# Slot rotation of the MLP's Winograd operand sums and where its counter is reset

A Trainium2 kernel in Tile, reviewed for correctness before it was run.

## The reference

~~~python
import math
import jax, jax.numpy as jnp
from jax import lax
import numpy as np
D_MODEL = 2048
BATCH = 1
SEQ = 256
DEPTH = 2
N_MIXERS = 2
N_MLSTM = (DEPTH + 1) // 2
N_GDN = DEPTH // 2
CHUNK = 64
EPS = 1e-6
ML_H = 4
ML_DV = D_MODEL // ML_H
ML_DQK = ML_DV // 2
GATE_SOFTCAP = 15.0
GK_H = 16
GV_H = 32
GD_K = 128
GD_V = 128
CONV_K = 4
MEM_LEN = 256
XA_H = 4
XA_DH = 128
D_FF = 4 * D_MODEL
ML_SPLITS = np.cumsum([ML_H * ML_DQK, ML_H * ML_DQK, ML_H * ML_DV, ML_H * ML_DV, ML_H]).tolist()
ML_IN = 2 * ML_H * ML_DQK + 2 * ML_H * ML_DV + 2 * ML_H
GDN_QKV = 2 * GK_H * GD_K + GV_H * GD_V
GDN_SPLITS = np.cumsum([GDN_QKV, GV_H * GD_V, GV_H]).tolist()
GDN_IN = GDN_QKV + GV_H * GD_V + 2 * GV_H
kernel_name = "hybrid_mlstm_gdn_memxattn_sandwich"
def rms_norm(x, g):
    xf = x.astype(jnp.float32)
    y = xf * lax.rsqrt(jnp.mean(xf * xf, axis=-1, keepdims=True) + EPS)
    return (y * g.astype(jnp.float32)).astype(x.dtype)
def l2_norm(x):
    return x * lax.rsqrt(jnp.sum(x * x, axis=-1, keepdims=True) + EPS)
def to_chunks(t):
    b, s, h = t.shape[:3]
    t = t.reshape((b, s // CHUNK, CHUNK, h) + t.shape[3:])
    return t.transpose((1, 0, 3, 2) + tuple(range(4, t.ndim)))
def from_chunks(t):
    nc, b, h, l, d = t.shape
    return t.transpose(1, 0, 3, 2, 4).reshape(b, nc * l, h, d)
def causal_dwconv(x, w):
    k, c = w.shape
    return lax.conv_general_dilated(x, w[:, None, :].astype(x.dtype), window_strides=(1,),
                                    padding=[(k - 1, 0)], dimension_numbers=("NWC", "WIO", "NWC"),
                                    feature_group_count=c)
def mlstm_mixer(h, w_in, b_gates, head_g, w_out):
    B, S, _ = h.shape
    p = (h @ w_in).astype(jnp.float32)
    q, k, v, o, ig, fg = jnp.split(p, ML_SPLITS, axis=-1)
    q = q.reshape(B, S, ML_H, ML_DQK) * (ML_DQK ** -0.5)
    k = k.reshape(B, S, ML_H, ML_DQK)
    v = v.reshape(B, S, ML_H, ML_DV)
    bg = b_gates.astype(jnp.float32)
    ig = GATE_SOFTCAP * jnp.tanh((ig + bg[:ML_H]) / GATE_SOFTCAP)
    fg = GATE_SOFTCAP * jnp.tanh((fg + bg[ML_H:]) / GATE_SOFTCAP)
    logf = jax.nn.log_sigmoid(fg)
    qc, kc, vc = to_chunks(q), to_chunks(k), to_chunks(v)
    igc, lfc = to_chunks(ig), to_chunks(logf)
    bcum = jnp.cumsum(lfc, axis=-1)
    causal = jnp.tril(jnp.ones((CHUNK, CHUNK), dtype=bool))
    dmat = jnp.where(causal, bcum[..., :, None] - bcum[..., None, :] + igc[..., None, :], -jnp.inf)
    dmax = dmat.max(-1)
    b_end = bcum[..., -1]
    w_end = b_end[..., None] - bcum + igc
    w_end_max = w_end.max(-1)
    def step(carry, xs):
        C, n, m = carry
        q_, k_, v_, b_, dm, dmx, be, we, wem = xs
        inter = b_ + m[..., None]
        mt = jnp.maximum(inter, dmx)
        a_inter = jnp.exp(inter - mt)
        pm = jnp.einsum('bhtd,bhsd->bhts', q_, k_) * jnp.exp(dm - mt[..., None])
        num = a_inter[..., None] * jnp.einsum('bhtd,bhde->bhte', q_, C) + jnp.einsum('bhts,bhse->bhte', pm, v_)
        den = a_inter * jnp.einsum('bhtd,bhd->bht', q_, n) + pm.sum(-1)
        out = num / jnp.maximum(jnp.abs(den), jnp.exp(-mt))[..., None]
        m_new = jnp.maximum(be + m, wem)
        a_state = jnp.exp(be + m - m_new)
        wk = k_ * jnp.exp(we - m_new[..., None])[..., None]
        C = a_state[..., None, None] * C + jnp.einsum('bhsd,bhse->bhde', wk, v_)
        n = a_state[..., None] * n + wk.sum(-2)
        return (C, n, m_new), out
    init = (jnp.zeros((B, ML_H, ML_DQK, ML_DV), jnp.float32),
            jnp.zeros((B, ML_H, ML_DQK), jnp.float32),
            jnp.zeros((B, ML_H), jnp.float32))
    _, hc = lax.scan(step, init, (qc, kc, vc, bcum, dmat, dmax, b_end, w_end, w_end_max))
    hs = rms_norm(from_chunks(hc), head_g.reshape(ML_H, ML_DV))
    y = hs.reshape(B, S, ML_H * ML_DV) * jax.nn.sigmoid(o)
    return y.astype(h.dtype) @ w_out
def gdn_mixer(h, w_in, conv_w, a_log, dt_bias, norm_g, w_out):
    B, S, _ = h.shape
    p = h @ w_in
    qkv, z, bt, a = jnp.split(p, GDN_SPLITS, axis=-1)
    qkv = jax.nn.silu(causal_dwconv(qkv, conv_w)).astype(jnp.float32)
    q, k, v = jnp.split(qkv, [GK_H * GD_K, 2 * GK_H * GD_K], axis=-1)
    q = l2_norm(q.reshape(B, S, GK_H, GD_K)) * (GD_K ** -0.5)
    k = l2_norm(k.reshape(B, S, GK_H, GD_K))
    q = jnp.repeat(q, GV_H // GK_H, axis=2)
    k = jnp.repeat(k, GV_H // GK_H, axis=2)
    v = v.reshape(B, S, GV_H, GD_V)
    beta = jax.nn.sigmoid(bt.astype(jnp.float32))
    g = -jnp.exp(a_log.astype(jnp.float32)) * jax.nn.softplus(a.astype(jnp.float32) + dt_bias.astype(jnp.float32))
    qc, kc, vc = to_chunks(q), to_chunks(k), to_chunks(v)
    betac, gam = to_chunks(beta), jnp.cumsum(to_chunks(g), axis=-1)
    diff = gam[..., :, None] - gam[..., None, :]
    strict = jnp.tril(jnp.ones((CHUNK, CHUNK), dtype=bool), -1)
    causal = jnp.tril(jnp.ones((CHUNK, CHUNK), dtype=bool))
    kb = kc * betac[..., None]
    vb = vc * betac[..., None]
    A = jnp.einsum('...id,...jd->...ij', kb, kc) * jnp.exp(jnp.where(strict, diff, -jnp.inf))
    U = lax.linalg.triangular_solve(A, vb, left_side=True, lower=True, unit_diagonal=True)
    W = lax.linalg.triangular_solve(A, kb * jnp.exp(gam)[..., None], left_side=True, lower=True, unit_diagonal=True)
    Aqk = jnp.einsum('...id,...jd->...ij', qc, kc) * jnp.exp(jnp.where(causal, diff, -jnp.inf))
    qg = qc * jnp.exp(gam)[..., None]
    kd = kc * jnp.exp(gam[..., -1:] - gam)[..., None]
    dl = jnp.exp(gam[..., -1])
    def step(Sst, xs):
        u_, w_, qg_, kd_, aqk_, dl_ = xs
        vn = u_ - jnp.einsum('bhld,bhde->bhle', w_, Sst)
        o = jnp.einsum('bhld,bhde->bhle', qg_, Sst) + jnp.einsum('bhls,bhse->bhle', aqk_, vn)
        Sst = dl_[..., None, None] * Sst + jnp.einsum('bhld,bhle->bhde', kd_, vn)
        return Sst, o
    S0 = jnp.zeros((B, GV_H, GD_K, GD_V), jnp.float32)
    _, oc = lax.scan(step, S0, (U, W, qg, kd, Aqk, dl))
    o = rms_norm(from_chunks(oc), norm_g) * jax.nn.silu(z.astype(jnp.float32).reshape(B, S, GV_H, GD_V))
    return o.reshape(B, S, GV_H * GD_V).astype(h.dtype) @ w_out
def mem_cross_attn(h, k_m, v_m, w_q, w_o):
    B, S, _ = h.shape
    q = (h @ w_q).reshape(B, S, XA_H, XA_DH)
    s = jnp.einsum('bshd,bmhd->bhsm', q, k_m).astype(jnp.float32) * (XA_DH ** -0.5)
    pr = jax.nn.softmax(s, axis=-1).astype(h.dtype)
    o = jnp.einsum('bhsm,bmhd->bshd', pr, v_m).reshape(B, S, XA_H * XA_DH)
    return o @ w_o
def sq_relu_mlp(h, w_up, w_down):
    u = jax.nn.relu(h @ w_up)
    return (u * u) @ w_down
def setup_inputs(seed: int = 0) -> dict:
    key = jax.random.key(seed)
    ks = jax.random.split(key, 24)
    f32 = jnp.float32
    def nrm(k, shape, fan_in):
        return jax.random.normal(k, shape, f32) * (fan_in ** -0.5)
    def gain(k, shape):
        return 1.0 + 0.02 * jax.random.normal(k, shape, f32)
    dt = jnp.exp(jax.random.uniform(ks[20], (N_GDN, GV_H), f32) * (math.log(0.1) - math.log(0.001)) + math.log(0.001))
    return {
        "x": jax.random.normal(ks[0], (BATCH, SEQ, D_MODEL), f32),
        "mem": jax.random.normal(ks[1], (BATCH, MEM_LEN, D_MODEL), f32),
        "norm_g": gain(ks[2], (DEPTH, 6, D_MODEL)),
        "mem_norm_g": gain(ks[3], (D_MODEL,)),
        "w_mem_kv": nrm(ks[4], (D_MODEL, 2 * XA_H * XA_DH), D_MODEL),
        "w_xq": nrm(ks[5], (DEPTH, D_MODEL, XA_H * XA_DH), D_MODEL),
        "w_xo": nrm(ks[6], (DEPTH, XA_H * XA_DH, D_MODEL), XA_H * XA_DH),
        "w_up": nrm(ks[7], (DEPTH, D_MODEL, D_FF), D_MODEL),
        "w_down": nrm(ks[8], (DEPTH, D_FF, D_MODEL), D_FF),
        "mlstm_w_in": nrm(ks[9], (N_MLSTM, D_MODEL, ML_IN), D_MODEL),
        "mlstm_b_gates": jnp.concatenate([0.1 * jax.random.normal(ks[10], (N_MLSTM, ML_H), f32),
                                          3.0 + 3.0 * jax.random.uniform(ks[11], (N_MLSTM, ML_H), f32)], axis=-1),
        "mlstm_head_g": gain(ks[12], (N_MLSTM, ML_H * ML_DV)),
        "mlstm_w_out": nrm(ks[13], (N_MLSTM, ML_H * ML_DV, D_MODEL), ML_H * ML_DV),
        "gdn_w_in": nrm(ks[14], (N_GDN, D_MODEL, GDN_IN), D_MODEL),
        "gdn_conv_w": nrm(ks[15], (N_GDN, CONV_K, GDN_QKV), CONV_K),
        "gdn_a_log": jnp.log(jax.random.uniform(ks[16], (N_GDN, GV_H), f32, 1.0, 16.0)),
        "gdn_dt_bias": dt + jnp.log(-jnp.expm1(-dt)),
        "gdn_norm_g": gain(ks[17], (N_GDN, GD_V)),
        "gdn_w_out": nrm(ks[18], (N_GDN, GV_H * GD_V, D_MODEL), GV_H * GD_V),
    }
def reference(x, mem, norm_g, mem_norm_g, w_mem_kv, w_xq, w_xo, w_up, w_down,
              mlstm_w_in, mlstm_b_gates, mlstm_head_g, mlstm_w_out,
              gdn_w_in, gdn_conv_w, gdn_a_log, gdn_dt_bias, gdn_norm_g, gdn_w_out):
    B = mem.shape[0]
    kv = (rms_norm(mem, mem_norm_g) @ w_mem_kv).reshape(B, MEM_LEN, 2, XA_H, XA_DH)
    k_m, v_m = kv[:, :, 0], kv[:, :, 1]
    for i in range(DEPTH):
        g = norm_g[i]
        j = i // N_MIXERS
        h = rms_norm(x, g[0])
        if i % N_MIXERS == 0:
            mix = mlstm_mixer(h, mlstm_w_in[j], mlstm_b_gates[j], mlstm_head_g[j], mlstm_w_out[j])
        else:
            mix = gdn_mixer(h, gdn_w_in[j], gdn_conv_w[j], gdn_a_log[j], gdn_dt_bias[j], gdn_norm_g[j], gdn_w_out[j])
        x = x + rms_norm(mix, g[1])
        h = rms_norm(x, g[2])
        x = x + rms_norm(mem_cross_attn(h, k_m, v_m, w_xq[i], w_xo[i]), g[3])
        h = rms_norm(x, g[4])
        x = x + rms_norm(sq_relu_mlp(h, w_up[i], w_down[i]), g[5])
    return x
_drawn_inputs = setup_inputs
def setup_inputs(seed=0):
    import zlib
    import numpy as np
    out = dict(_drawn_inputs(seed))
    spreads = {}
    factors = {}
    for name, (base, spread) in spreads.items():
        noise = np.random.default_rng([zlib.crc32(name.encode()), seed]).standard_normal(out[name].shape)
        drawn = base * np.exp(spread * noise) if base else spread * noise
        out[name] = __import__('jax').numpy.asarray(drawn.astype(out[name].dtype))
    for name, factor in factors.items():
        out[name] = (out[name] * factor).astype(out[name].dtype)
    return out
~~~

## The kernel before

This version deadlocked:

~~~text
DeadlockException: Deadlock detected!
Tile g2_10816 (needed by I-10817, InstDMACopy from kernel.py::527) is waiting for a slot of tag 'gain' of pool 'tmp' (bufs=2); all of that tag's slots are held by g0_9961, g1_9963.
Tile s0_5264 (needed by I-5270, InstTensorCopy from kernel.py::960) is waiting for a slot of tag 's00' of pool 'mp' (bufs=1); all of that tag's slots are held by s0_5174.
Tile rawp109_5787 (needed by I-5788, InstDMACopy from kernel.py::56) is waiting for a slot of tag 'xs1' of pool 'const' (bufs=1); all of that tag's slots are held by rawp103_5578.
Tile tsum103_5583 (needed by I-5584, InstTensorTensor from kernel.py::67) is waiting for a slot of tag 'tsum' of pool 'mp' (bufs=1); all of that tag's slots are held by tsum100_5485.
Tile raw108_0_5768 (needed by I-5769, InstDMACopy from kernel.py::111) is waiting for a slot of tag 'raw' of pool 'wraw' (bufs=4); all of that tag's slots are held by raw102_0_5552, raw102_8_5554, raw105_0_5677, raw105_8_5679.
Tile hi101_5505 (needed by I-5507, InstTensorCopy from kernel.py::71) is waiting for a slot of tag 'hi' of pool 'whi' (bufs=3); all of that tag's slots are held by hi100_5483, hi97_5392, hi98_5414.
Tile ssum_5661 (needed by I-5665, InstTensorTensor from kernel.py::957) is waiting for a slot of tag 'ssum' (without tag= or offset=, a tile's tag is its name) of pool 'mp' (bufs=1); all of that tag's slots are held by ssum_5263.
[cut]
~~~

Parts that the change does not touch are left out, as marked.

~~~python
from contextlib import ExitStack
import concourse.bass as bass
from concourse import mybir
from concourse.masks import make_identity
from concourse._compat import with_exitstack
F32 = mybir.dt.float32
F32R = mybir.dt.float32r
AF = mybir.ActivationFunctionType
ALU = mybir.AluOpType
AX = mybir.AxisListType
PSUM = bass.MemoryType.PSUM
P = 128
T = 256
D = 2048
KB = D // P
UK = 4
UN = 512
EPS = 1e-6
ML_H, ML_DQK, ML_DV = 4, 256, 512
CAP = 15.0
GV_H, GK_H = 32, 16
GDN_QKV, GDN_Z = 8192, 4096
XA_H, XA_DH = 4, 128
D_FF = 8192
NQ = 8
FQ = D_FF // NQ
FK = FQ // P
FULL = (0, 2, 4)
URGENT = 200
COL_MEM, COL_HEAD, COL_GDN, COL_CONV = 192, 208, 224, 256
SOLVE_FROM = 6
class Weights:
    def __init__(self, tc, ctx, ahead, bufs):
        self.nc, self.tc = tc.nc, tc
        self.raw = ctx.enter_context(tc.tile_pool(name="wraw", bufs=bufs[0]))
        self.hi = ctx.enter_context(tc.tile_pool(name="whi", bufs=bufs[1]))
        self.lo = ctx.enter_context(tc.tile_pool(name="wlo", bufs=bufs[2]))
# ... lines 38 to 48 left out
    def begin_pair(self, key, src, part):
        nc, i = self.nc, self.done
        nf = 4 if part else 3
        if part == 0:
            self.n_pair += 1
            raw = self.rawp.tile([P, UK, UN], F32, tag=f"xs{self.n_pair % 2}", name=f"rawp{i}")
# ... lines 55 to 61 left out
        def split():
            ht = self.hi.tile([P, UK, UN], F32R, tag="hi", name=f"hi{i}")
            lt = self.lo.tile([P, UK, UN], F32R, tag="lo", name=f"lo{i}")
# ... lines 65 to 74 left out
            t = self.tsum.tile([P, UK, UN], F32, tag="tsum", name=f"tsum{i}")
# ... lines 76 to 86 left out
    def begin(self, place=None):
# ... lines 88 to 97 left out
        def take_tiles():
# ... lines 99 to 103 left out
            tiles.append(self.hi.tile([P, kb, un], F32R, tag="hi", name=f"hi{i}"))
            tiles.append(self.lo.tile([P, kb, un], F32R, tag="lo", name=f"lo{i}"))
# ... lines 106 to 108 left out
        for k0 in range(0, kb, hb):
            raw = self.raw.tile([P, hb, un], F32, tag="raw", name=f"raw{i}_{k0}")
# ... lines 111 to 150 left out
def trunk(ctx: ExitStack, tc, x, mem, norm_g, mem_norm_g, w_mem_kv, w_xq, w_xo, w_up, w_down,
# ... lines 152 to 154 left out
    V, S, G, PE = nc.vector, nc.scalar, nc.gpsimd, nc.tensor
    const = ctx.enter_context(tc.tile_pool(name="const", bufs=1))
    ws = Weights(tc, ctx, ahead=3, bufs=(4, 3, 3))
    ws.rawp = const
    acts = ctx.enter_context(tc.tile_pool(name="acts", bufs=1))
    tmp = ctx.enter_context(tc.tile_pool(name="tmp", bufs=2))
    small = ctx.enter_context(tc.tile_pool(name="small", bufs=2))
    ps = ctx.enter_context(tc.tile_pool(name="ps", bufs=1, space=PSUM))
# ... lines 163 to 198 left out
    ident = const.tile([P, P], F32, name="ident")
    make_identity(nc, ident)
    ones = const.tile([P, P], F32, name="ones")
    G.memset(ones, 1.0)
    warm = const.tile([P, 1], F32, name="warm")
    eps_t = const.tile([P, 1], F32, name="eps_t")
# ... lines 205 to 209 left out
    masks, tri_gt = const.tile([P, 2, P], F32, name="masks"), const.tile([P, P], F32, name="tri_gt")
    tri_lt, tri_le = mask(masks[:, 0, :], ALU.is_gt, 1), mask(masks[:, 1, :], ALU.is_ge, 1)
    mask(tri_gt, ALU.is_gt, -1)
    def behind(ins, *others):
        for o in others:
            tc.add_manual_dep(ins.ins, o.ins.name, mybir.DependencyInfo(
                mybir.DependencyClass.NoSync, mybir.DependencyReason.DATA), reason="issue order")
    cols = const.tile([P, 512], F32, name="cols")
    rows = acts.tile([P, 4, P], F32, tag="h15", name="rows")
    mrows = small.tile([KB, P], F32, tag="mrows", bufs=1, name="mrows")
# ... lines 220 to 222 left out
    bg = const.tile([P, 8], F32, name="bg")
# ... lines 224 to 229 left out
    def psum(name):
        return ps.tile([P, 512], F32, tag="ps", bufs=3, name=name)
    def acc(name):
        return ps.tile([P, 512], F32, tag="acc", bufs=5, name=name)
    def t256(name, bufs=4):
        return tmp.tile([P, T], F32, tag="t256", bufs=bufs, name=name)
# ... lines 236 to 249 left out
    class Rms:
        def __init__(self, name, n=4):
            self.ss, self.name, self.n = small.tile([P, 2, n], F32, tag=f"ss{n}{name}", name="ss" + name), name, n
        def add(self, src, t, c):
            if self.n == 4:
                junk = tmp.tile([P, 512], F32, tag="pair", bufs=3, name="junk")
            else:
                junk = acts.tile([P, 1024], F32, tag="y0", name="junk")
            return S.activation(junk, src, AF.Square, accum_out=self.ss[:, t, c : c + 1])
        def sums(self):
            r = small.tile([P, 2], F32, tag="s" + self.name, name="s" + self.name)
# ... lines 261 to 295 left out
    def extra_unit(tag, t0):
        def place(j):
            if not isinstance(tag, str):
                return [tag.tile([P, 384], F32R, name=f"xw{i}{j}") for i in range(2)]
            return [acts.tile([P, UN], F32R, tag=f"{tag}{t0 + 4 * i + j}", name=f"xw{tag}{i}{j}") for i in range(2)]
# ... lines 301 to 382 left out
    def prod_few(key, srcs):
# ... lines 384 to 388 left out
        two = small.tile([2 * n, n], F32, tag="two" + key, bufs=1, name="two" + key)
# ... lines 390 to 472 left out
    def new_x():
        return [const.tile([P, D], F32, tag=f"xs{t}", name=f"xs{t}") for t in range(2)]
# ... lines 475 to 491 left out
    def new_h(n=KB):
        return [acts.tile([P, 2 * T], F32R, tag=f"h{k}", name=f"h{k}") for k in range(n)]
    def new_u(n=KB):
        return [acts.tile([P, 2 * T], F32R, tag=f"u{k}", name=f"u{k}") for k in range(n)]
    def spread_sb(r, name):
        p_ = psum(name)
        spread(p_, r[:, 0:1], r[:, 1:2])
        b = acts.tile([P, T], F32, tag="rb", bufs=2, name="rb")
        S.copy(b, p_[:, 0:T])
        return b
    class Scales:
        def __init__(self, rstd, name):
            self.rstd, self.name, self.made = rstd, name, None
        def _make(self):
            if self.made is None:
                r = self.rstd()
                self.made = (r, spread_sb(r, self.name + "_rb"))
            return self.made
        tok = property(lambda self: self._make()[0])
        row = property(lambda self: self._make()[1])
    class Post:
        def __init__(self, l, s, nxt, bias=None, warm=False, early=False):
            self.l, self.s, self.nxt, self.bias, self.g, self.r = l, s, nxt, bias, {}, {}
            self.warm, self.added, self.last_a, self.last_v, self.first = warm, None, None, None, None
            self.y = [acts.tile([P, 2, 512], F32, tag=f"y{c}", name=f"y{c}") for c in range(4)]
# ... lines 517 to 520 left out
        def load_gain(self, ch):
            if self.early:
                self.g[ch] = acts.tile([P, 512], F32, tag=f"u{12 + ch}", name=f"g{ch}")
            else:
                self.g[ch] = tmp.tile([P, 512], F32, tag="gain", name=f"g{ch}")
# ... lines 526 to 530 left out
        def take(self, ch, t, a, plus=False):
# ... lines 532 to 538 left out
            if ch == 2:
                p_ = self.pre[t] = small.tile([P, 1], F32, tag=f"pre{t}", name="pre")
# ... lines 541 to 543 left out
            if ch == 3:
                r = self.r[t] = small.tile([P, 1], F32, tag=f"rpost{t}", name="rpost")
# ... lines 546 to 549 left out
                if not self.nxt:
                    self.y3[t] = tmp.tile([P, 512], F32, tag="pair", bufs=3, name="y3")
# ... lines 552 to 577 left out
        def half(self, ch, t):
# ... lines 579 to 581 left out
            for i in (0, 2, 1, 3):
                kb = ch * 4 + i
                if t == 0:
                    self.h[kb] = acts.tile([P, 2 * T], F32R, tag=f"h{kb}", name=f"h{kb}")
# ... lines 586 to 589 left out
        def both(self, ch):
            self.h[ch * 4 : ch * 4 + 4] = [acts.tile([P, 2 * T], F32R, tag=f"h{kb}", name=f"h{kb}")
# ... lines 592 to 644 left out
    kv = kv_stack.enter_context(tc.tile_pool(name="kv", bufs=1))
    kmT = kv.tile([P, XA_H, T], F32, name="kmT")
    vm = kv.tile([P, 2, 512], F32, name="vm")
    mtok = [acts.tile([P, 2, 512], F32, tag=f"y{c}", name=f"mtok{c}") for c in range(4)]
# ... lines 649 to 724 left out
    h0 += [acts.tile([P, 2 * T], F32R, tag="h15", name="h15")]
# ... lines 726 to 749 left out
    def mlstm(sc, h, rms, before):
        rs = Scales(rms.rstd, "ml")
        qk = [acts.tile([P, 2, T], F32, tag=f"u{f}", name=f"qk{f}") for f in range(8)]
# ... lines 753 to 760 left out
        gz = small.tile([P, 2, 8], F32, tag="gz", name="gz")
# ... lines 762 to 764 left out
        th = small.tile([P, 2, 8], F32, tag="gz2", name="th")
        S.activation(th, gz, AF.Tanh, scale=1.0 / CAP)
        ig, e, u, um, lf = (small.tile([P, 2, 4], F32, tag=f"mg{i}", name=f"mg{i}") for i in range(5))
# ... lines 768 to 776 left out
        for hd in range(ML_H):
            l0 = sc.tile([P, T], F32, tag="l0", name="l0")
            l1 = sc.tile([P, P], F32, tag="l1", name="l1")
# ... lines 780 to 787 left out
            dm = sc.tile([P, 3, P], F32, tag="dm", name="dm")
# ... lines 789 to 792 left out
            sp = psum("sp")
            for blk, st, tt in ((0, 0, 0), (1, 1, 1), (2, 0, 1)):
                for f in range(2):
                    PE.matmul(sp[:, blk * P : (blk + 1) * P], qk[hd * 2 + f][:, 1, st * P : (st + 1) * P],
                              qk[hd * 2 + f][:, 0, tt * P : (tt + 1) * P], start=(blk == 0 and f == 0),
                              stop=(f == 1), skip_group_check=True)
            pm_ = sc.tile([P, 3, P], F32, tag="pm", bufs=4, name="pm")
            V.tensor_tensor(pm_, sp[:, 0:384].rearrange("p (b t) -> p b t", b=3), dm, ALU.mult)
            pm.append(pm_)
        dp = psum("dp")
        for hd in range(ML_H):
            for t, blks in ((0, (0,)), (1, (2, 1))):
                for i, b in enumerate(blks):
                    c = (hd * 2 + t) * 2
                    PE.matmul(dp[:, c : c + 2], pm[hd][:, b, :], ones[:, 0:2], start=(i == 0), stop=(i == len(blks) - 1))
        rd = sc.tile([P, 8], F32, tag="rd", bufs=1, name="rd")
        nd = sc.tile([P, 8], F32, tag="nd", bufs=1, name="nd")
        V.tensor_scalar(rd, dp[:, 0:16:2], 1.0, None, ALU.max)
        V.tensor_scalar(nd, dp[:, 0:16:2], -1.0, None, ALU.mult)
        V.tensor_tensor(rd, rd, nd, ALU.max)
        V.reciprocal(rd, rd)
        vs = {}
        num = [acts.tile([P, 4, T], F32, tag=f"y{k}", name=f"num{k}") for k in range(4)]
        def head_out(hd):
            hs = sc.tile([P, T], F32, tag="hs", name="hs")
            v = vs[hd]
            for f in range(4):
                c = f * P
                np_ = psum("np")
                PE.matmul(np_[:, 0:T], v[:, 0, c : c + P], pm[hd][:, 0:3:2, :], start=True, stop=False,
                          skip_group_check=True)
                PE.matmul(np_[:, P:T], v[:, 1, c : c + P], pm[hd][:, 1, :], start=False, stop=True,
                          skip_group_check=True)
                S.copy(num[hd][:, f, :], np_[:, 0:T])
                add_square(hs, num[hd][:, f, :], f == 0, V)
            cb = sc.tile([P, 2], F32, tag="cb", name="cb")
            rd_ = rd[:, hd * 2 : hd * 2 + 2]
            V.tensor_tensor(cb, token_sums([hs], "hs"), rd_, ALU.mult)
            V.tensor_tensor(cb, cb, rd_, ALU.mult)
            rsqrt(cb, cb, 1.0 / ML_DV, eps_t)
            V.tensor_tensor(cb, cb, rd_, ALU.mult)
            cp = psum("cp")
            spread(cp, cb[:, 0:1], cb[:, 1:2])
            for f in range(4):
                c = COL_HEAD + hd * 4 + f
                V.scalar_tensor_tensor(num[hd][:, f, :], num[hd][:, f, :], cols[:, c : c + 1], cp[:, 0:T],
                                       ALU.mult, ALU.mult)
        def ev_v(c, t, a):
            if t == 0:
                vs[c] = sc.tile([P, 2, 512], F32, tag="v", name="v")
            S.activation(vs[c][:, t, :], a, AF.Copy, scale=rs.tok[:, t : t + 1])
            if t == 1:
                head_out(c)
        prod_tok("v", h, 4, ev_v)
        y = new_u()
        def ev_o(f, a):
            d = join(a, "o")
            V.tensor_tensor(d, d, rs.row, ALU.mult)
            S.activation(d, d, AF.Sigmoid)
            V.tensor_tensor(d, d, num[f // 4][:, f % 4, :], ALU.mult)
            split_into(y[f], d)
        prod_feat("o", h, KB, ev_o)
        return y, Post(0, 1, (0, 2))
    def out_proj(key, y, post, free, plus=False, more=None):
        post.more = more
        prod_tok(key, y, 4, lambda ch, t, a: post.take(ch, t, a, plus), post=post, free=free)
        return post.advance()
    def cross(sc, l, lead):
        h, rms = lead.h, lead.x_rms
        rs = small.tile([P, 2], F32, tag="rs", name="rs")
        kmT = sc.tile([P, XA_H, T], F32, bufs=1, name="kmT")
        nc.gpsimd.dma_start(kmT.rearrange("p h m -> p (h m)"), km_d)
        vm = sc.tile([P, 2, 512], F32, bufs=1, name="vm")
        nc.gpsimd.dma_start(vm.rearrange("p m d -> p (m d)"), vm_d)
        prs, sums, soft, then = [], [], [], {}
        def scales(c):
            if c == 3:
                rt = rms.rstd()
                V.tensor_scalar(rs, rt, XA_DH ** -0.5, None, ALU.mult)
                S.activation(warm, rt[:, 0:1], AF.Exp)
        def ev_q(f, b):
            qT = sc.tile([P, T], F32, tag="xq", name="xq")
            join(b, "xq", dst=qT)
            sp = psum("xs")
            for t in range(2):
                m = PE.matmul(sp[:, t * T : (t + 1) * T], qT[:, t * P : (t + 1) * P], kmT[:, f, :], start=True, stop=True)
            then[4 * f + 2] = [m]
            mx = small.tile([P, 2], F32, tag="mx", name="mx")
            V.tensor_reduce(mx, sp.rearrange("p (t m) -> p t m", t=2), AX.X, ALU.max)
            V.scalar_tensor_tensor(mx, mx, -1.0, rs, ALU.mult, ALU.mult)
            pr = sc.tile([P, 2, T], F32, tag="pr", bufs=4, name="pr")
            sm = small.tile([P, 2], F32, tag="sm", name="sm")
            for t in range(2):
                a = S.activation(pr[:, t, :], sp[:, t * T : (t + 1) * T], AF.Exp, bias=mx[:, t : t + 1],
                                 scale=rs[:, t : t + 1], accum_out=sm[:, t : t + 1])
            sums.append(sm)
            V.reciprocal(sm, sm)
            for t in range(2):
                v = V.tensor_scalar(pr[:, t, :], pr[:, t, :], sm[:, t : t + 1], None, ALU.mult)
            prs.append(pr)
            soft.append((a, v))
        prod_feat("xq", h, XA_H - 1, ev_q, before=scales, lead=lead)
        o = new_u(XA_H)
        def attend(f):
            tp = psum("xt")
            for m in range(2):
                for t in range(2):
                    PE.transpose(tp[:, m * T + t * P : m * T + (t + 1) * P], prs[f][:, t, m * P : (m + 1) * P], ident)
            prT = sc.tile([P, 2, T], F32, tag="prT", name="prT")
            S.copy(prT, tp.rearrange("p (m t) -> p m t", m=2))
            op = psum("xop")
            for m in range(2):
                PE.matmul(op[:, 0:T], vm[:, m, f * P : (f + 1) * P], prT[:, m, :], start=(m == 0), stop=(m == 1))
            return split_into(o[f], op[:, 0:T])
        done = [attend(f) for f in range(XA_H - 1)]
        prod_tall("xq", h, 1, lambda f, a: ev_q(XA_H - 1, a), ahead=1, then=then)
        for halves, others in ((lead.units[1][1:], soft[0]), (ws.begin(), done[1])):
            for half in halves:
                for ins, other in zip(half(), others):
                    behind(ins, other)
        attend(XA_H - 1)
        S.sqrt(warm, sums[-1][:, 0:1])
        return out_proj("xo", o, Post(l, 3, (l, 4), warm=True, early=True), (("h", 8), ("u", 4)))
    def mlp_bias(rms):
        s2 = small.tile([P, 2], F32, tag="s2", name="s2")
        V.tensor_scalar(s2, rms.sums(), 1.0 / D, EPS, ALU.mult, ALU.add)
        V.scalar_tensor_tensor(s2, s2, EPS, s2, ALU.mult, ALU.mult)
        return s2
    class Half:
        made, late = 0, []
        def __init__(self, mp, par, combine):
            self.mp, self.combine, self.forms = mp, combine, []
            self.u = [acts.tile([P, 2 * T], F32R, tag=f"u{par * FK + k}", name=f"u{par * FK + k}") for k in range(FK)]
        def evac(self, f, b):
            if f % 4 == 0:
                self.full = self.mp.tile([P, 4, T], F32, tag="u32", bufs=2, name="u32")
            full, h_ = self.full[:, f % 4, :], t256("h_up")
            with tc.high_priority(offset=URGENT):
                S.copy(full, b.t[:, 0:T])
                a = S.copy(h_, b.t[:, T:])
            nc.gpsimd.dma_start(full, h_, accum_op=ALU.add)
            Half.flush(a)
            Half.late.append((self, f, self.full))
        @classmethod
        def flush(cls, other=None):
            for half, f, all_ in cls.late:
                full = all_[:, f % 4, :]
                a = S.activation(full, full, AF.Relu)
                if other:
                    behind(a, other)
                S.activation(full, full, AF.Square)
                split_into(half.u[f], full)
                if half.combine and f % 4 == 3:
                    half.combos(f // 4, all_)
            cls.late = []
        def combos(self, half, all_):
            a = all_.rearrange("p (j i) (t x) -> p j i t x", j=2, t=2)
            (a11, a21), (a12, a22) = ([a[:, :, i, t, :] for t in range(2)] for i in range(2))
            s_ = self.mp.tile([P, 4, 2, P], F32, tag="ssum", name="ssum")
            i = self.made % 3
            h_, l_ = (acts.tile([P, 4, 2, P], F32R, tag=f"y{2 + n}", name=f"s{n}") if i == 2 else
                      self.mp.tile([P, 4, 2, P], F32R, tag=f"s{n}{i}", name=f"s{n}") for n in range(2))
            Half.made += 1
            V.tensor_tensor(s_[:, 0], a21, a22, ALU.add)
            V.tensor_tensor(s_[:, 2], a11, a21, ALU.subtract)
            V.tensor_tensor(s_[:, 1], s_[:, 0], a11, ALU.subtract)
            V.tensor_tensor(s_[:, 3], a12, s_[:, 1], ALU.subtract)
            S.copy(h_, s_)
            V.tensor_tensor(l_, s_, h_, ALU.subtract)
            self.forms.append((h_, l_))
        def form(self, i, j):
            h_, l_ = self.forms[j // 2]
            return h_[:, i, j % 2, :], l_[:, i, j % 2, :]
        def block(self, k, t):
            u = self.u[k]
            return u[:, t * P : (t + 1) * P], u[:, T + t * P : T + (t + 1) * P]
    def mlp(l, lead):
        mp_stack = ExitStack()
        mp = ws.tsum = mp_stack.enter_context(tc.tile_pool(name="mp", bufs=1))
        h = lead.h
        cur = Half(mp, 0, True)
        def first_evac(f, b):
            cur.evac(f, b)
            if f == 3:
                for t in range(2):
                    S.copy(xt[t][:1, 0:1], xt[t][:1, 0:1])
                park()
        prod_feat("up", h, FK, first_evac, lead=lead)
        Half.made = 0
        sums_d = tc.dram_tile([15, P, 512], F32, name="sums_d")
        post, kept = None, None
        def store(i, n, st, first):
            nc.gpsimd.dma_start(sums_d[i : i + n].rearrange("a p n -> p a n"), st, **({} if first else dict(accum_op=ALU.add)))
        def keep(i, tiles, first, tag=None):
            n = len(tiles)
            if tag:
                st = acts.tile([P, 2, 512], F32, tag=tag, name="kept")
            else:
                st = tmp.tile([P, 1, 512], F32, tag="pair", bufs=3, name="kept")
            for q, b in enumerate(tiles):
                S.copy(st[:, q, :], b)
            store(i, n, st, first)
        def keep_group(g, banks, part, first):
            if kept:
                for i in ((0, 1, 2), (3, 4, 5, 6))[part]:
                    V.tensor_tensor(kept[i], banks[i], kept[i], ALU.add)
            elif part == 0:
                keep(7 * g, banks[:2], first, "y0")
                keep(7 * g + 2, banks[2:3], first)
            else:
                keep(7 * g + 3, banks[3:5], first, "y1")
                keep(7 * g + 5, banks[5:6], first)
                keep(7 * g + 6, banks[6:7], first)
        def fetch(g):
            c11, c21, c12, m5 = (post.y[2 * g + ch][:, t, :] for ch in range(2) for t in range(2))
            m1, m6, m7 = (tmp.tile([P, 512], F32, tag="pair", bufs=3, name=f"m{i}") for i in range(3))
            k_ = [m1, c11, c12, m5, m6, m7, c21]
            for i, d in enumerate(k_):
                nc.gpsimd.dma_start(d, sums_d[7 * g + i])
            return k_
        def combine(k_):
            m1, c11, c12, m5, m6, m7, c21 = k_
            for d, a, b, op in ((m6, m6, m1, ALU.add), (m7, m7, m6, ALU.add), (c11, c11, m1, ALU.add),
                                (c12, c12, m6, ALU.add), (c12, c12, m5, ALU.add), (m5, m5, m7, ALU.add),
                                (c21, m7, c21, ALU.subtract)):
                V.tensor_tensor(d, a, b, op)
        def keep_plain(ch, t, a, first):
            st = tmp.tile([P, 1, 512], F32, tag="pair", bufs=3, name="kept")
            if (ch, t) == (0, 1):
                S.activation(st[:, 0, :], a, AF.Copy, scale=-1.0)
            else:
                S.copy(st[:, 0, :], a)
            i = {(0, 0): 8, (1, 0): 9, (0, 1): 13, (1, 1): 14}[ch, t]
            store(i, 1, st, first and i == 14)
        for c in range(NQ - 1):
            nxt = Half(mp, (c + 1) % 2, c < NQ - 2)
            full, end = c in FULL, c == NQ - 2
            if end:
                post = Post(l, 5, (1, 0) if l == 0 else None)
                combine(fetch(1))
                d = post.y[3][:, 1, :]
                m = tmp.tile([P, 512], F32, tag="pair", bufs=3, name="m")
                nc.gpsimd.dma_start(m, sums_d[14])
                V.tensor_tensor(d, d, m, ALU.add)
                kept = fetch(0)
            for f in range(FK):
                hi, lo, nk, _ = ws.take("up")
                a = psum("up")
                for k in range(nk):
                    PE.matmul(a, hi[k], h[k][:, :], start=(k == 0), stop=False, skip_group_check=True)
                for k in range(nk):
                    PE.matmul(a[:, T:], lo[k], h[k][:, 0:T], start=False, stop=(k == nk - 1), skip_group_check=True)
                nxt.evac(f, Bank(a, True))
                g, j, parts = (f // 4, f % 4, (0, 1)) if full else (0, f // 2, (f % 2,))
                if j == 0 and parts[0] == 0:
                    banks = [acc(f"m{i}") for i in range(5)] + [psum(f"m{i}") for i in range(5, 7)]
                for part in parts:
                    hi, lo, nf, _ = ws.take("down2")
                    if part == 0:
                        lhs = [cur.block(2 * j, 0), cur.block(2 * j + 1, 0), cur.form(3, j)]
                        to = (0, 1, 2)
                    else:
                        lhs = [cur.form(0, j), cur.form(1, j), cur.form(2, j), cur.block(2 * j + 1, 1)]
                        to = (3, 4, 5, 6)
                    for i in range(nf):
                        (sh, sl), a = lhs[i], banks[to[i]]
                        PE.matmul(a, sh, hi[i], start=(j == 0), stop=False)
                        PE.matmul(a, sh, lo[i], start=False, stop=False)
                        PE.matmul(a, sl, hi[i], start=False, stop=(j == FK // 2 - 1))
                    if j == FK // 2 - 1:
                        keep_group(g, banks, part, c == 0)
            if end:
                combine(kept)
            if end:
                unpark()
            if not full:
                Half.flush()
                first = c == min(i for i in range(NQ) if i not in FULL)
                prod_tok("down", cur.u, 2, lambda ch, t, a: post.add(ch + 2, t, a, False) if end else
                         keep_plain(ch, t, a, first))
            cur = nxt
        mp_stack.close()
        u = cur.u
        post.bias = mlp_bias(lead.x_rms)
        if l == 0:
            return out_proj("down", u, post, (("h", 8), ("u", 0)), True)
        def last(ch, t, a):
            post.take(ch, t, a, True)
            if ch == 3:
                for i in range(4):
                    post.residual(i, t)
                    (nc.sync if i % 2 else nc.scalar).dma_start(out[0, t * P : (t + 1) * P, i * 512 : (i + 1) * 512],
                                                                xk[i][:, t, :])
        prod_tok("down", u, 4, last, split=True)
    def softplus(z, n):
        a, e, u, m, r = (acts.tile([P, 2, n], F32, tag=f"u{8 + i}", name="sp_" + nm) for i, nm in enumerate("aeumr"))
        V.tensor_scalar(a, z, -1.0, None, ALU.mult)
        V.tensor_tensor(a, a, z, ALU.max)
        S.activation(e, a, AF.Exp, scale=-1.0)
        V.tensor_scalar(u, e, 1.0, None, ALU.add)
        V.tensor_scalar(r, u, -1.0, None, ALU.add)
        V.tensor_scalar(m, r, 0.0, None, ALU.is_equal)
        V.tensor_tensor(r, r, m, ALU.add)
        V.reciprocal(r, r)
        S.activation(u, u, AF.Ln)
        V.tensor_tensor(u, u, r, ALU.mult)
        V.tensor_tensor(u, u, m, ALU.add)
        V.tensor_tensor(u, u, e, ALU.mult)
        V.scalar_tensor_tensor(z, z, 0.0, u, ALU.max, ALU.add)
    def gdn(g0, lead):
        h, rms = lead.h, lead.x_rms
        at_d = tc.dram_tile([GV_H // 4, P, 6, 4, P], F32, name="at_d")
        a_d = tc.dram_tile([P, 2, 32, 32], F32, name="a_d")
        tn_d = tc.dram_tile([P, 2, 32, 32], F32, name="tn_d")
        t_d = tc.dram_tile([P, 2, 32, 32], F32, name="t_d")
        rk_d = tc.dram_tile([32, 2, P], F32, name="rk_d")
        v_d = tc.dram_tile([GV_H // 4, P, 2, 512], F32, name="v_d")
        z_d = tc.dram_tile([4, P, 2, 512], F32, name="z_d")
        g_d = tc.dram_tile([32, 2 * P], F32, name="g_d")
        rs = Scales(rms.rstd, "gd")
        nrk = g0.tile([P, 2, GK_H], F32, name="nrk")
        bq = g0.tile([P, 2, GK_H], F32, name="bq")
        def conv(ch, a, dst):
            pad = gp.tile([P, 3 + T], F32, tag="pad", bufs=4, name="pad")
            G.memset(pad[:, 0:3], 0.0)
            d = join(a, "cv")
            padded.append(V.tensor_tensor(pad[:, 3:], d, rs.row, ALU.mult))
            w = [cols[:, COL_CONV + j * 64 + ch : COL_CONV + j * 64 + ch + 1] for j in range(4)]
            c = t256("cv")
            S.activation(c, pad[:, 3:], AF.Copy, scale=w[3])
            for j in range(3):
                V.scalar_tensor_tensor(c, pad[:, j : j + T], w[j], c, ALU.mult, ALU.add)
            S.activation(dst, c, AF.Silu)
        vts, padded, steps = {}, [], {3: 12, 4: 8, 5: 6, 6: 6}
        def prod_v(c):
            vts[c] = [acts.tile([P, 2, T], F32, tag=f"u{c % 2 * 2 + i}", name=f"vT{c}_{i}") for i in range(2)]
            return prod_tall("gv", h, 4, lambda f, a: conv(32 + c * 4 + f, a, vts[c][f // 2][:, f % 2, :]),
                             wide=c not in steps)
        def store_v(c):
            for t in range(2):
                vp = psum("vp")
                for f in range(4):
                    PE.transpose(vp[:, f * P : (f + 1) * P], vts[c][f // 2][:, f % 2, t * P : (t + 1) * P], ident)
                o_ = acts.tile([P, 512], F32, tag=f"u{14 + t}", name=f"v4_{c}_{t}")
                S.copy(o_, vp)
                nc.gpsimd.dma_start(v_d[c, :, t, :], o_)
        gp_stack = ExitStack()
        gp = gp_stack.enter_context(tc.tile_pool(name="gp", bufs=1))
        with tc.tile_pool(name="gd1", bufs=1) as sc:
            dtb = sc.tile([P, 32], F32, name="dtb")
            nc.scalar.dma_start(dtb, gdn_dt_bias[0:1].to_broadcast([P, 32]))
            na = sc.tile([P, 32], F32, name="na")
            nc.scalar.dma_start(na, gdn_a_log[0:1].to_broadcast([P, 32]))
            z = sc.tile([P, 2, 64], F32, name="ab_z")
            def gates():
                p_ = prod_few("ab", h)
                for t in range(2):
                    V.tensor_scalar(z[:, t, 0:32], p_[:, t, 0:32], rs.tok[:, t : t + 1], -1.0, ALU.mult, ALU.mult)
                    V.scalar_tensor_tensor(z[:, t, 32:64], p_[:, t, 32:64], rs.tok[:, t : t + 1], dtb, ALU.mult, ALU.add)
                softplus(z, 64)
                lnb = sc.tile([P, 2, 32], F32, name="lnb")
                V.tensor_scalar(lnb, z[:, :, 0:32], -1.0, None, ALU.mult)
                g = sc.tile([P, 2, 32], F32, name="g")
                for t in range(2):
                    V.scalar_tensor_tensor(g[:, t, :], z[:, t, 32:64], -1.0, na, ALU.mult, ALU.mult)
                p_ = psum("suf")
                PE.matmul(p_[:, 0:32], tri_gt, g[:, 0, :], start=True, stop=True)
                for t in range(2):
                    PE.matmul(p_[:, 32 + t * 32 : 64 + t * 32], tri_le, g[:, t, :], start=True, stop=True)
                    PE.matmul(p_[0:32, P + t * P : 2 * P + t * P], g[:, t, :], tri_le, start=True, stop=True)
                cumr = acts.tile([32, 2 * P], F32, tag="u13", name="cumr")
                V.tensor_copy(cumr, p_[0:32, P : 3 * P])
                nc.gpsimd.dma_start(g_d, cumr)
                sufb = sc.tile([P, 32], F32, name="sufb")
                V.tensor_tensor(sufb, p_[:, 0:32], lnb[:, 0, :], ALU.add)
                cum = sc.tile([P, 2, 32], F32, name="cum")
                V.tensor_copy(cum, p_[:, 32:96].rearrange("p (t h) -> p t h", t=2))
                cml = sc.tile([P, 2, 32], F32, name="cml")
# ... lines 1171 to 1173 left out
            def load_rows(grp):
                rows_of[grp] = []
                for tt in range(2):
                    r_ = acts.tile([P, 4, P], F32, tag=f"u{8 + grp % 2 * 2 + tt}", name="grow")
# ... lines 1178 to 1180 left out
            def decays(grp):
                dm = [acts.tile([P, 2, 3, P], F32, tag=f"y{grp % 2 * 2 + i}", name="gdm") for i in range(2)]
# ... lines 1183 to 1196 left out
            def prod_q(c):
                def ev(f, a):
                    if f == 0:
                        qks[c] = [acts.tile([P, 2, T], F32, tag=f"u{(c % 2) * 4 + i}", name=f"gqk{c * 4 + i}")
# ... lines 1201 to 1209 left out
            def norms(c):
                sp = psum("l2")
                for i in range(4):
                    sq = acts.tile([P, 2, T], F32, tag=f"u{12 + i % 2}", name="l2sq")
# ... lines 1214 to 1219 left out
                rk = sc.tile([P, 2, 4], F32, tag="rk", bufs=2, name="rk")
# ... lines 1221 to 1224 left out
            def pairs(grp):
                dm = decays(grp)
                at = g0.tile([P, 6, 4, P], F32, tag="at", name="at")
                for kh in range(2):
                    i = grp % 2 * 2 + kh
                    t_, rk = qks[grp // 2][i], rks[grp // 2]
                    gm = sc.tile([P, 2, 3, P], F32, tag="gm", bufs=2, name="gm")
# ... lines 1232 to 1251 left out
            def early_z(c):
                def ev(ch, t, a):
                    o_ = acts.tile([P, 512], F32, tag=f"u{14 + t}", name="zst")
# ... lines 1255 to 1273 left out
            rkt = sc.tile([32, P], F32, name="rkt")
# ... lines 1275 to 1277 left out
        with tc.tile_pool(name="gd2", bufs=1) as sc:
            def solve():
                rki = sc.tile([P, 2, 1, 32], F32, name="rki")
                nc.gpsimd.dma_start(rki, rk_d.rearrange("r v (c i) -> (r v c) i", c=2))
                tm = sc.tile([P, 2, 32, 32], F32, name="tm")
                tn = [acts.tile([P, 32, 32], F32, tag=f"y{2 + i}", name="tnt") for i in range(2)]
                clear = G.memset(tm, 0.0)
                G.memset(tm.rearrange("p s c i -> p s (c i)")[:, :, 0:1024:33], 1.0)
                work = g0.tile([P, 2560], F32, tag="at", name="solve_w")
# ... lines 1287 to 1316 left out
        with tc.tile_pool(name="gd3", bufs=1) as sc:
            tfs = [sc.tile([P, 2, 4, P], F32, name=f"tf{i}") for i in range(2)]
            tns = [sc.tile([P, 2, 4, 64], F32, name=f"tn{i}") for i in range(2)]
# ... lines 1320 to 1322 left out
            ab = g0.tile([P, 6, 4, P], F32, tag="at", name="ab")
            half = [slice(c2 * 64, c2 * 64 + 64) for c2 in range(2)]
            vs, zss = {}, {}
            def load(grp):
                vs[grp] = sc.tile([P, 2, 512], F32, tag="vt", bufs=2, name="vt")
# ... lines 1328 to 1341 left out
            def load_z(grp):
                if 4 <= grp < GV_H // 4:
                    zss[grp] = sc.tile([P, 2, 512], F32, tag="zs", name="zs")
# ... lines 1345 to 1349 left out
            def core(grp, zs, ys):
# ... lines 1351 to 1391 left out
                na_ = tmp.tile([P, 512], F32, tag="pair", bufs=3, name="na")
# ... lines 1393 to 1419 left out
                ss = sc.tile([P, 2, 4], F32, tag="ss", bufs=2, name="ss")
                for tt in range(2):
# ... lines 1422 to 1427 left out
                    sq = tmp.tile([P, 4, P], F32, tag="pair", bufs=3, name="osq")
# ... lines 1429 to 1451 left out
            def gate(g4):
                zs = acts.tile([P, 2, 512], F32, tag=f"y{g4 % 2}", name="zs")
# ... lines 1454 to 1470 left out
    for l in range(2):
        if l == 0:
            with tc.tile_pool(name="ml", bufs=2) as sc:
                y, post = mlstm(sc, h0, xrms, x_rest)
        else:
            ws.first = 400
            with tc.tile_pool(name="g0", bufs=1) as g0:
                y, post = gdn(g0, lead)
            ws.first = 0
        with tc.tile_pool(name="wx", bufs=1) as wx:
            key, free = (("g_out", (("u", 8), ("u", 0))), ("m_out", (("h", 8), ("u", 0))))[l == 0]
            lead = out_proj(key, y, post, free, l == 1, wx)
            with tc.tile_pool(name="xa", bufs=2) as sc:
                lead = cross(sc, l, lead)
        lead = mlp(l, lead)
_INS = ["x", "mem", "norm_g", "mem_norm_g", "w_mem_kv", "w_xq", "w_xo", "w_up", "w_down", "mlstm_w_in",
        "mlstm_b_gates", "mlstm_head_g", "mlstm_w_out", "gdn_w_in", "gdn_conv_w", "gdn_a_log", "gdn_dt_bias",
        "gdn_norm_g", "gdn_w_out"]
def kernel(**inputs):
# ... lines 1490 to 1495 left out
    for name in _INS:
        a = np.ascontiguousarray(inputs[name])
        arrays[f"in_{name}"] = a
        args.append(nc.dram_tensor(f"in_{name}", a.shape, mybir.dt.from_np(a.dtype), kind="ExternalInput").ap())
    args.append(nc.dram_tensor("out_x", inputs["x"].shape, F32, kind="ExternalOutput").ap())
# ... lines 1501 to 1505 left out
~~~

## The change

The MLP's down projection uses a Winograd-style seven-product scheme, so each 1024-wide hidden block but the last needs two sets of operand sums (hi and lo). Three slot pairs hold these sets in rotation: two in the `mp` pool and one borrowed from the idle `y2`/`y3` slots of `acts`. `Half.made` picks the pair. The change starts that count before the first hidden block, so that block's two sets join the same rotation as all later ones, in both layers.

~~~diff
--- before.py
+++ after.py
@@ -969,17 +969,17 @@
     def mlp(l, lead):
         mp_stack = ExitStack()
         mp = ws.tsum = mp_stack.enter_context(tc.tile_pool(name="mp", bufs=1))
         h = lead.h
+        Half.made = 0
         cur = Half(mp, 0, True)
         def first_evac(f, b):
             cur.evac(f, b)
             if f == 3:
                 for t in range(2):
                     S.copy(xt[t][:1, 0:1], xt[t][:1, 0:1])
                 park()
         prod_feat("up", h, FK, first_evac, lead=lead)
-        Half.made = 0
         sums_d = tc.dram_tile([15, P, 512], F32, name="sums_d")
         post, kept = None, None
         def store(i, n, st, first):
             nc.gpsimd.dma_start(sums_d[i : i + n].rearrange("a p n -> p a n"), st, **({} if first else dict(accum_op=ALU.add)))
~~~

## The check

The check is the build for the chip, then a run in the instruction-level simulator with its race detector on. The run must end, and the outputs must be finite and agree with the reference within bounds. The ways it can end:

A. it passes
B. a data race: two accesses to the same memory (SBUF, PSUM or DRAM) that nothing orders, a PSUM bank conflict among them
C. a semaphore race: a wait that different increments can meet, or an increment or clear that is not ordered with a wait and can change what the wait sees
D. deadlock or hang: instructions wait on each other for ever, whether the build finds the cycle, the simulator stops, or the run times out
E. NaN or inf turns up in an output or on the way
F. wrong values: finite, but they differ from the reference by more than the check allows
G. a read of memory that was never written or still holds another tile's data, or an access out of bounds
H. the build refuses the kernel: no space, an operand or instruction that the hardware rules do not allow, or a check of the builder such as low-precision accumulation
I. the chip stops the program with an error

## The review, before the run

**The reported deadlock.** `flush` runs one evacuation late. Set 0 of block 0 (f=3) is therefore built when f=4 is evacuated, inside `prod_feat`. Set 1 (f=7) is built at the first `nxt.evac` of c=0.

The old reset stood between the two, so both took `i = 0` and tag `s00`. Set 0 is read until c=0, f=5, through `self.forms[j // 2]` with j=1. Set 1 is already needed at f=2. That matches `s0_5264` waiting on `s0_5174`. The hi, raw, `tsum` and `xs1` waits read as weight units queued up behind it.

**Rotation after the change.** Sets are numbered in build order, with pair = n % 3:
- Block 0: n=0 (s00), n=1 (s01). Last reads are c=0 f=5 and f=7.
- Block 1: n=2 (y2/y3) at c=0 f=4; n=3 (s00) at c=1 f=0, after f=5 of c=0. Last reads are c=1 f=3 and f=7.
- Block 2: n=4 (s01) at c=1 f=4; n=5 (y2/y3) at the flush ending c=1, after f=3. Last reads are c=2 f=5 and f=7.
- Block 3: n=6 (s00) at c=2 f=4; n=7 (s01) at c=3 f=0. Last reads are c=3 f=3 and f=7.
- Block 4: n=8 (y2/y3) at c=3 f=4; n=9 (s00) at the end of c=3. Last reads are c=4 f=5 and f=7.
- Block 5: n=10 (s01) at c=4 f=4; n=11 (y2/y3) at c=5 f=0. Last reads are c=5 f=3 and f=7.
- Block 6: n=12 (s00) at c=5 f=4; n=13 (s01) at the end of c=5.

Every reuse comes after the previous owner's last read in code order. Block 7 has `combine` false and builds none.

**Borrowed y2/y3.** `Post` claims all four y slots at c=6. The last set there, n=11, is read until c=5 f=7, and n=12 and n=13 stay in `mp`. With the old offset, n=12 would have landed in y2/y3 across that claim, so the new origin also closes a second cycle. `keep` uses only `"y0"` and `"y1"`. The cross-attention `Post` tiles should be consumed while h is formed, before n=2.

**Second layer.** `Half.made` is reset again on entry to `mlp`. `Half.late` is empty by then, because c=6 is not in `FULL` and ends with `Half.flush()`.

**Other slots, in code order.**
- `u32` (2 bufs): the third tile is claimed at the next f=0. The first was last read in the flush at f=4.
- PSUM `ps` (3 bufs): m5, m6 and one `up` bank. `acc` (5 bufs): m0 to m4. `keep_group` drains them before the next claim.
- `pair` (3 bufs): `combine(fetch(1))` finishes before `m`; `fetch(0)` then holds three until `combine(kept)`. No visible code claims one in between.
- Hidden tiles alternate u0..u7 and u8..u15. Block 2 first writes u0 at c=1, after block 0's last read in c=0.
- `xs0`/`xs1`: parked at f==3; `unpark()` follows the last pair of c=6.

**Space and rules.** The tag set and tile sizes are unchanged, and the earlier version traced through to scheduling. Each tile of a set is 4·2·128·4 = 4 KiB, the same as a y tile.

**Races.** No manual semaphore is involved. The changed slot choices are ordinary tile dependencies, and the DRAM accumulation goes through the tracked `sums_d`.

**Values.** The counter selects storage only. The sums are S1=a21+a22, S2=S1−a11, S3=a11−a21 and S4=a12−S2. `combine` gives c11=M1+M2, c12=M1+M6+M3+M5, c21=M1+M6+M7−M4 and c22=M1+M6+M7+M5, as the scheme requires. `keep_plain` negates the slot that is later subtracted. Slot 14 is written plainly first at c=1. Banks start at j==0.

**Uninitialised reads.** Sets are written by `S.copy(h_, s_)` and the subtraction before `form` returns them. Slots 0..13 of `sums_d` are written plainly at c=0.

**Least trust.** The weight prefetch in `begin` and `begin_pair` is partly hidden. Its order around the switch from `down2` pairs to `down` units (raw 4, hi 3, `tsum` 1) was not reached by the stalled schedule. The change does not alter it.

Chances: A 0.86, B 0.01, C 0.01, D 0.06, E 0.01, F 0.03, G 0.01, H 0.01, I 0.00.

Forecast: A.

## The result

The version passed the check.

## Why

The diff moves only `Half.made = 0`. The version before it deadlocked in the build and this one passed, so the move is enough to clear every wait printed in that report. The `[cut]` part of the report stays unseen.

**The old collision.** `flush` runs one evacuation late, so block 0's first set (f = 3) is built when f = 4 is evacuated, inside `prod_feat`. Its second set (f = 7) is built at the evacuation of c = 0, f = 0. In layer 0 the old reset stood between the two, so `i = self.made % 3` was 0 both times and both took tag `s00`.

In code order the holder `s0_5174` is the first set and the waiter `s0_5264` the second. This is the only pair of `s00` owners, in either layer of the old version, where the later one is claimed before the earlier one's last read. In layer 1 the old count entered at 13, so the first and third sets would both take `s01`, the third claimed at c = 0, f = 4, before the first one's last read at f = 5; no printed wait names that tag.

Read from the code, the cycle closes as follows (no printed wait names `acc`):
- The waiter needs the holder's last read, at c = 0, f = 5 (`self.forms[j // 2]` with j = 1).
- That product goes into banks claimed at f = 4. Tag `acc` has `bufs=5`, and the first group holds all five until `keep_group` at f = 3.
- `keep_group` needs the products of f = 2 and f = 3, which read the waiter.

`ssum_5661` waits for `ssum_5263`, which stays held until the blocked `S.copy(h_, s_)` and the subtraction after it have read it.

**The new rotation.** There are 14 sets per layer, numbered n = 0 to 13 in build order, with slot pair n % 3. Three of the reuses are these:
- n = 3 is claimed at c = 1, f = 0. n = 0 was last read at c = 0, f = 5.
- n = 5 is claimed in the flush that ends c = 1. n = 2 was last read at c = 1, f = 3.
- n = 11 is claimed at c = 5, f = 0. n = 8 was last read at c = 4, f = 5.

The remaining reuses follow the same pattern, so each claim comes after the previous owner's last read in code order. With only two pairs, n = 2 would be claimed at c = 0, f = 4, before n = 0's last read at f = 5 (not run).

**The borrowed `y2`/`y3`.** At c = 6, `combine(fetch(1))` fills `post.y[2]` and `post.y[3]`. The last set there, n = 11, is read until c = 5, f = 7. Block 6's sets, n = 12 and 13, lie in `s00` and `s01`. From the old origin, n = 12 would have counted as 11 and sat in `y2`/`y3` while still to be read at c = 6. Whether that alone deadlocks is not run.

**The second layer.** The reset gives layer 1 the same numbering. A layer leaves the count at 14, so without it layer 1's n = 12 would count as 26, and 26 % 3 = 2 puts it back in `y2`/`y3` (not run). `Half.late` is empty on entry, because c = 6 is not in `FULL` and ends with `Half.flush()`.

**Values.** The counter picks storage only. `form` returns tiles written by `S.copy(h_, s_)` and `V.tensor_tensor(l_, s_, h_, ALU.subtract)`. The products and signs are untouched by the change.

**Not settled.** No run changes the number of pairs by itself. The weight prefetch and the readers of the cross-attention `y` tiles lie in lines left out above. For those, the pass is the only evidence.

## On a chip

The pass says nothing of speed, and no chip run is shown. The accumulating DMAs into `sums_d` need the earlier DMA's full completion count first, and those into `full` need the ScalarE copy into it finished first. The Trainium skill, "DMA: Bandwidth & Descriptors", reports that on trn2 another DMA's write that lands between an accumulate's read and its write is lost. The code writes no such wait by hand and leaves it to the generated semaphores, so a chip run would test those.

## The review in hindsight

The forecast was right. The deciding step was the table of build trips against last reads, set by set, with the one-evacuation delay of `flush` and the two forms of `j` for full and split trips. It showed that no slot is claimed before its owner's last read, and that n = 11 is the last set in `y2`/`y3` before `Post` takes them.

Three points were looser than the rest:
- "Set 1 is already needed at f=2" names the ends of the old cycle but not the middle. The five `acc` banks, held until `keep_group` at f = 3, are enough by the code to keep the read at f = 5 from going first; the queued weight units may hold it back as well.
- "so the new origin also closes a second cycle" was not counted out. A claim ahead of the last read in code order is shown, but nothing shows that the reads at c = 6 depend on that claim.
- The `g2_10816` wait on tag `gain` and the `ssum` wait were not accounted for. `ssum` follows from the blocked copy. Of `gain`, the pass shows only that the wait cleared.

"The cross-attention `Post` tiles should be consumed while h is formed" stayed an expectation; the readers are in lines left out above.

## What to carry to other kernels

Where a counter picks a slot by remainder, number the sets from the reset in the order they are built, not the order they are declared. A delayed flush can put a reset between two sets of one block. For each slot, compare the trip of the next claim with the trip of the previous owner's last read. Repeat this for a second pass through the code, and for any other owner that borrows the same tag.
